# A change to a kernel

A Trainium2 kernel in Tile. Each change is traced through the code before it is run; then its result is given, and at the end why.

## The inputs

From the reference program:

~~~python
D_MODEL = 1024
BATCH = 1
SEQ = 256
DEPTH = 1
CHUNK = 64
Q_BLOCK = 128
EPS = 1e-6
MLSTM_HEADS = 4
MLSTM_HD = D_MODEL // MLSTM_HEADS
MLSTM_W = MLSTM_HEADS * MLSTM_HD
CONV_K = 4
DIFF_HEADS = 8
DIFF_HD = D_MODEL // (2 * DIFF_HEADS)
DIFF_W = DIFF_HEADS * 2 * DIFF_HD
RET_HEADS = 4
RET_HD = D_MODEL // RET_HEADS
RET_W = RET_HEADS * RET_HD
FFN_HIDDEN = -(-8 * D_MODEL // (3 * 256)) * 256
IN_SIZES = (MLSTM_W, MLSTM_W, MLSTM_W, MLSTM_W, MLSTM_HEADS, MLSTM_HEADS,
            DIFF_W, DIFF_W, DIFF_W,
            RET_W, RET_W, RET_W, RET_W,
            3 * D_MODEL)
N_IN = sum(IN_SIZES)
DEPTH_2 = 2
GRID_W = 64
CTX_LEN = 256
N_MIXERS = 2
N_A = (DEPTH_2 + 1) // 2
N_B = DEPTH_2 // 2
D_MIX = D_MODEL
CHUNK_2 = 128
CM_GROUPS = 8
CM_GROUP_DIM = D_MIX // CM_GROUPS
SSM_GROUP = 16
SSM_GROUPS = D_MIX // SSM_GROUP
SSM_STATE = 64
PEER_HEADS = 8
PEER_KEYS = 128
PEER_EXPERTS = PEER_KEYS * PEER_KEYS
PEER_TOPK = 16
PEER_DKEY = 512
PEER_DHALF = PEER_DKEY // 2
def setup_inputs(seed=0):
    out = dict(first_inputs(seed))
    for name, value in second_inputs(seed + 1).items():
        if name != "x":
            out[name + "_2"] = value
    return out
def setup_inputs(seed=0):
    import zlib
    import numpy as np
    out = dict(_drawn_inputs(seed))
    spreads = {}
    factors = {'ctx_2': 64.0,
     'c_ctx_2': 64.0,
     'ada_b_2': 4.336,
     'norm1_g_2': 8.0,
     'norm2_g_2': 8.0,
     'final_g_2': 7.388,
     'cm_ln_g_2': 8.0,
     'cm_ln_b_2': 8.0,
     'cm_b_s_2': 8.0,
     'ssm_lam_re_2': 64.0,
     'ssm_lam_im_2': 44.328,
     'ssm_log_step_2': 56.384,
     'ssm_b_re_2': 64.0,
     'ssm_b_im_2': 64.0,
     'ssm_c_re_2': 64.0,
     'ssm_c_im_2': 64.0,
     'peer_w_q_2': 5.151,
     'peer_keys_2': 5.132,
     'peer_u_2': 5.716,
     'peer_v_2': 5.097}
    for name, (base, spread) in spreads.items():
        noise = np.random.default_rng([zlib.crc32(name.encode()), seed]).standard_normal(out[name].shape)
        drawn = base * np.exp(spread * noise) if base else spread * noise
        out[name] = __import__('jax').numpy.asarray(drawn.astype(out[name].dtype))
    for name, factor in factors.items():
        out[name] = (out[name] * factor).astype(out[name].dtype)
    return out
~~~

## The kernel

This version passes the check below. Parts that the changes do not touch are left out, as marked.

~~~python
import math
from contextlib import ExitStack
import numpy as np
import concourse.bass as bass
import concourse.tile as tile
from concourse import bacc, mybir
from concourse._compat import with_exitstack
from concourse.bass_utils import run_bass_kernel_spmd
F32 = mybir.dt.float32
F32R = mybir.dt.float32r
I32 = mybir.dt.int32
U32 = mybir.dt.uint32
AF = mybir.ActivationFunctionType
ALU = mybir.AluOpType
AX = mybir.AxisListType
P = 128
S = 256
D = 1024
KD = 8
NT = 2
EPS = 1e-6
BIG = 3.0e38
FH = 22
LOW = 10**7
SPLB = 3
POOL1 = (1, 4, 7, 10, 13)
ACT1 = (2, 6, 11)
EVAC_V = ()
GAT = 3
UNITS = 12
CAND = [(0, 1, 16), (1, 1, 8), (2, 2, 5), (4, 4, 3), (8, 8, 1)]
NCAND = sum(r * n for _, r, n in CAND)
class Weights:
    def __init__(self, c, src, n, size=4096):
        self.per = n // 2
        self.tiles = []
        self.n = 2048 // self.per
        for h in range(2):
            lo, hi = h * 2048, min(size, (h + 1) * 2048)
            if lo >= hi:
                break
            t = c.wp.tile([P, 2048], F32, tag="w", name="w")
            c.nc.sync.dma_start(t[:, : hi - lo], src[:, lo:hi])
            self.tiles.append(t)
    def __getitem__(self, i):
        j = i % self.per
        return self.tiles[i // self.per][:, j * self.n : (j + 1) * self.n]
    def rows(self, i, n):
        j = i % self.per
        return self.tiles[i // self.per][:, j * self.n : (j + n) * self.n]
class Ctx:
    def __init__(self, tc, I, pools):
        self.tc = tc
        self.nc = tc.nc
        self.I = I
        self.__dict__.update(pools)
        self.flip = 0
        self.lo_turn = 0
        self.lo_pool = 0.0
    def clone(self, **pools):
        c = Ctx(self.tc, self.I, {})
        c.__dict__.update(self.__dict__)
        c.__dict__.update(pools)
        return c
    def low(self):
        return self.tc.high_priority(-LOW)
    def ps(self, pool=None):
        return (pool or self.psum).tile([P, 512], F32, tag="b", name="psb")
    def w(self, src, n, size=4096):
        return Weights(self, src, n, size)
    def half(self):
        return self.tmp.tile([P, 512], F32, tag="half", name="half")
    def setup(self):
        nc, I, pers = self.nc, self.I, self.pers
        def load(name, shape):
            t = pers.tile(shape, F32, name=name)
            nc.scalar.dma_start(t, I[name])
            return t
        cv = pers.tile([P, KD, 2], F32, name="cvec")
        nc.sync.dma_start(cv, I["cvec"])
        self.sc = pers.tile([P, KD, 2], F32, name="sc")
        nc.scalar.activation(self.sc, cv, AF.Silu)
        self.sc4 = pers.tile([P, KD, 4], F32R, name="sc4")
# ... lines 84 to 110 left out
    def rstd(self, ss, n, width):
        nc = self.nc
        r = self.sm.tile([P, width], F32, tag=f"rstd{width}", name="rstd")
        nc.vector.tensor_scalar(r, ss, 1.0 / n, EPS, ALU.mult, ALU.add)
        nc.scalar.activation(r, r, AF.Sqrt)
        nc.vector.reciprocal(r, r)
        return r
    def sumsq(self, parts):
        nc = self.nc
        ss = self.sm.tile([P, NT, 2], F32, tag="ss", name="ss")
        for t in range(NT):
            for cc in range(2):
                nc.scalar.activation(self.half(), parts[t][cc], AF.Square, accum_out=ss[:, t, cc : cc + 1])
        s1 = self.sm.tile([P, NT], F32, tag="s1", name="s1")
        nc.vector.tensor_tensor(s1, ss[:, :, 0], ss[:, :, 1], ALU.add)
        return s1
# ... lines 127 to 146 left out
    def rows_scaled(self, src, r, t, cc):
        xh = self.half()
        sv = src[:, t, cc * 512 : (cc + 1) * 512]
        self.flip ^= 1
        if self.flip:
            self.nc.scalar.mul(xh, sv, r[:, t : t + 1])
        else:
            self.nc.vector.tensor_scalar(xh, sv, r[:, t : t + 1], None, ALU.mult)
        return xh
# ... lines 156 to 173 left out
    def norm_h3(self, pool, src, scale, bias=None, perm=False):
        hh, hl = (pool.tile([P, KD, S], F32R, tag=f"hs{j}", name=f"hs{j}") for j in range(2))
        def put(t, cc, full):
            o = (slice(None), slice(4 * cc, 4 * cc + 4), slice(t * P, (t + 1) * P))
            self.nc.scalar.copy(hh[o], full)
            self.nc.vector.tensor_tensor(hl[o], full, hh[o].bitcast(F32), ALU.subtract)
        self.norm_feat(src, scale, bias, put, perm)
        return hh, hl
    def transpose_h3(self, pool, src, tags, scale=None):
        nc = self.nc
        hh, hl = (pool.tile([P, KD, S], F32R, tag=t, name=t) for t in tags)
# ... lines 185 to 201 left out
    def split(self, src, pool=None, tag="sp", n=1024, bufs=SPLB):
        nc = self.nc
        pool = pool or self.spl
        hi = pool.tile([P, n], F32R, tag=tag + "h", name=tag + "h", bufs=bufs)
        lo = pool.tile([P, n], F32R, tag=tag + "l", name=tag + "l", bufs=bufs)
# ... lines 207 to 214 left out
    def mm_tok(self, ps, w, hT, t):
        for k in range(KD):
            self.nc.tensor.matmul(ps, hT[:, k, t * P : (t + 1) * P], w[k], start=k == 0, stop=k == KD - 1)
# ... lines 218 to 232 left out
    def mm3_feat(self, ps, block, h3):
        hh, hl = h3
        mm = self.nc.tensor.matmul
        wh, wl = self.split(block)
        for k in range(KD):
            ks = slice(k * P, (k + 1) * P)
            mm(ps, wh[:, ks], hh[:, k, :], start=k == 0, stop=False)
            mm(ps, wh[:, ks], hl[:, k, :], start=False, stop=False)
            mm(ps, wl[:, ks], hh[:, k, :], start=False, stop=k == KD - 1)
    def bcast_row(self, pool, src, n, tag):
        t = pool.tile([P, n], F32, tag=tag, name=tag)
        self.nc.scalar.dma_start(t, src.partition_broadcast(P))
        return t
def first_norm(c, x, pool):
    g = pool.tile([P, 4, KD], F32, name="gains")
    c.nc.scalar.dma_start(g, c.I["norm_gains_t"])
    return g, c.norm_h3(pool, x, g[:, 0, :])
def first_block(c, x, g, h3, hp, fill):
    nc, I = c.nc, c.I
    tc = c.tc
    with ExitStack() as ctx:
        b1 = ctx.enter_context(tc.tile_pool(name="b1", bufs=1))
        conv = b1.tile([P, 16, 4], F32, name="conv")
        nc.scalar.dma_start(conv, I["conv_t"])
        wg = b1.tile([P, KD, 8], F32, name="wg")
        nc.scalar.dma_start(wg, I["w_gate"])
        gbi = b1.tile([4, 1], F32, name="gbi")
        gbf = b1.tile([4, 1], F32, name="gbf")
        nc.scalar.dma_start(gbi, I["gate_bias"][0])
        nc.scalar.dma_start(gbf, I["gate_bias"][1])
        y = b1.tile([P, NT, D], F32, name="y")
        def gates(branch):
            sgs = []
            for cc in range(2):
                gs = c.mm3_tok(c.w(I["w_in_t"][10 + 2 * branch + cc], KD), h3, c.psum2)
                for t in range(NT):
                    sg = b1.tile([P, 512], F32, tag="sg", name="sg", bufs=4)
                    nc.scalar.activation(sg, gs[t], AF.Sigmoid)
                    sgs.append(sg)
            return sgs
        def gated(branch, sgs, o3, first):
            for cc in range(2):
                os_ = c.mm3_tok(c.w(I["w_branch_t"][branch, cc], KD), o3)
                for t in range(NT):
                    sg, po = sgs[cc * 2 + t], os_[t]
                    ys = y[:, t, cc * 512 : (cc + 1) * 512]
                    if first:
                        nc.vector.tensor_tensor(ys, sg, po, ALU.mult)
                    else:
                        nc.vector.tensor_tensor(sg, sg, po, ALU.mult)
                        nc.vector.tensor_tensor(ys, ys, sg, ALU.add)
        def tok_out(i, dst, func=None):
            for cc in range(2):
                outs = c.mm3_tok(c.w(I["w_in_t"][i + cc], KD), h3)
                for t in range(NT):
                    dst(t, cc, outs[t])
        def feat_out(i, dst):
            for cc in range(2):
                wt = c.w(I["w_in_f"][i + cc], 4)
                for f in range(4):
                    ps = c.ps()[:, :S]
                    c.mm3_feat(ps, wt[f], h3)
                    dst(cc * 4 + f, ps)
        sgs = gates(0)
        with tc.tile_pool(name="ml", bufs=1) as ml:
            pg = c.ps()
            pf = c.ps()
            wgs = c.split(wg.rearrange("p k j -> p (k j)"), ml, "wg", 64, 1)
            wgh, wgl = (w.rearrange("p (k j) -> p k j", k=KD) for w in wgs)
            for js, o in ((slice(0, 4), pg[:4, :S]), (slice(4, 8), pf[:4, :S])):
                for k in range(KD):
                    nc.tensor.matmul(o, wgh[:, k, js], h3[0][:, k, :], start=k == 0, stop=False)
                    nc.tensor.matmul(o, wgh[:, k, js], h3[1][:, k, :], start=False, stop=False)
                    nc.tensor.matmul(o, wgl[:, k, js], h3[0][:, k, :], start=False, stop=k == KD - 1)
            gi = ml.tile([4, S], F32, name="gi")
            zf = ml.tile([4, S], F32, name="zf")
            nc.vector.tensor_scalar(gi, pg[:4, :S], gbi, None, ALU.add)
            nc.vector.tensor_scalar(zf, pf[:4, :S], gbf, None, ALU.add)
            az = ml.tile([4, S], F32, tag="az", name="az")
# ... lines 312 to 314 left out
            lf = ml.tile([4, S], F32, name="lf")
            nc.vector.scalar_tensor_tensor(lf, zf, 0.0, az, ALU.min, ALU.subtract)
            ones = ml.tile([4, S], F32, name="ones4")
# ... lines 318 to 331 left out
            gt = ml.tile([P, NT, 2, 4], F32, name="gt")
            nc.vector.tensor_copy(gt.rearrange("p t a h -> p (t a h)"), pt[:, : NT * 8])
            causal = ml.tile([P, P], F32, name="causal")
            nc.scalar.dma_start(causal, I["causal"])
            qk = [ml.tile([P, KD, S], F32, tag=f"mqk{j}", name=f"mqk{j}") for j in range(2)]
            for j in range(2):
                def conv_silu(f, ps, j=j):
                    wv = conv[:, j * 8 + f, :]
                    a = ml.tile([P, S], F32, tag="cv", name="cv", bufs=2)
                    nc.vector.tensor_scalar(a, ps, wv[:, 3:4], None, ALU.mult)
                    for s in range(1, 4):
                        nc.vector.scalar_tensor_tensor(
                            a[:, s:], ps[:, : S - s], wv[:, 3 - s : 4 - s], a[:, s:], ALU.mult, ALU.add
                        )
                    nc.scalar.activation(qk[j][:, f, :], a, AF.Silu)
                feat_out(2 * j, conv_silu)
            v = ml.tile([P, NT, 4, 260], F32, name="mv")
            nc.vector.memset(v[:, :, :, 256:260], 1.0)
            def put_v(t, cc, ps):
                c.evac(v[:, t, 2 * cc : 2 * cc + 2, :256], ps.rearrange("p (h e) -> p h e", h=2))
            tok_out(0, put_v)
            so = ml.tile([P, NT, D], F32, name="so")
            tok_out(2, lambda t, cc, ps: nc.scalar.activation(so[:, t, cc * 512 : (cc + 1) * 512], ps, AF.Sigmoid))
            num = y
            den = ml.tile([P, NT, 4], F32, name="den")
            ssq = ml.tile([P, NT, 4], F32, name="ssq")
            for h in range(4):
                pm = c.ps()
                nc.tensor.matmul(pm[:, :S], c.ident[:4, h : h + 1].to_broadcast([4, P]), mu, start=True, stop=True)
                sw = ml.tile([P, NT, S], F32, tag="sw", name="sw", bufs=2)
                for st in range(NT):
                    t0 = st * P
                    n = S - t0
                    e = ml.tile([P, S], F32, tag="ew", name="ew", bufs=2)
# ... lines 366 to 387 left out
            dn = ml.tile([P, NT, 4], F32, name="dn")
# ... lines 389 to 402 left out
        with tc.tile_pool(name="rt", bufs=1) as rt:
            qT = rt.tile([P, KD, S], F32, tag="rq", name="rq")
            kT = rt.tile([P, KD, S], F32, tag="rk", name="rk")
            feat_out(8, lambda f, ps: c.evac(qT[:, f, :], ps))
            feat_out(10, lambda f, ps: c.evac(kT[:, f, :], ps))
            v = rt.tile([P, NT, D], F32, name="rv")
            tok_out(6, lambda t, cc, ps: c.evac(v[:, t, cc * 512 : (cc + 1) * 512], ps))
            so = rt.tile([P, NT, D], F32, name="rso")
            tok_out(8, lambda t, cc, ps: nc.scalar.activation(so[:, t, cc * 512 : (cc + 1) * 512], ps, AF.Silu))
            ssq = rt.tile([P, NT, 4], F32, name="rssq")
            num = rt.tile([P, NT, D], F32, name="rnum")
            for h in range(4):
                sw = rt.tile([P, NT, S], F32, tag="rsw", name="rsw", bufs=2)
                decay = rt.tile([P, S], F32, tag="decay", name="decay", bufs=2)
# ... lines 417 to 444 left out
        with ExitStack() as dctx:
            df0 = dctx.enter_context(tc.tile_pool(name="df0", bufs=1))
            df = df0
            sub = df.tile([P, 1], F32, name="sub")
            nc.scalar.dma_start(sub, I["diff_subln_t"])
            ls = df.tile([P, 2], F32, name="ls")
            nlam = df.tile([P, 1], F32, name="nlam")
            LAM_INIT = 0.8 - 0.6 * math.exp(-0.3 * 0)
            with tc.tile_pool(name="lm", bufs=1) as lm:
                lmb = lm.tile([P, 4, 64], F32, name="lmb")
                nc.scalar.dma_start(lmb, I["diff_lambda"].partition_broadcast(P))
                pr = lm.tile([P, 2, 64], F32, name="pr")
# ... lines 457 to 461 left out
            df = dctx.enter_context(tc.tile_pool(name="df", bufs=1))
            dist = df.tile([P, 384], F32, name="dist")
            nc.scalar.dma_start(dist, I["diff_dist"])
            qT = df.tile([P, KD, S], F32, tag="dq", name="dq")
            kT = df.tile([P, KD, S], F32, tag="dk", name="dk")
            feat_out(4, lambda f, ps: c.evac(qT[:, f, :], ps))
            feat_out(6, lambda f, ps: c.evac(kT[:, f, :], ps))
            v = df.tile([P, NT, D], F32, name="dv")
            tok_out(4, lambda t, cc, ps: c.evac(v[:, t, cc * 512 : (cc + 1) * 512], ps))
            ssq = df.tile([P, NT, 8], F32, name="dssq")
            num = df.tile([P, NT, D], F32, name="dnum")
            for h in range(8):
                slope = 2.0 ** (-8.0 * (h + 1.0) / 8)
                s = df.tile([P, 2, 384], F32, tag="ds", name="ds", bufs=2)
# ... lines 476 to 484 left out
                mx = c.sm.tile([P, NT, 2], F32, tag="mx", name="mx")
                sm = c.sm.tile([P, NT, 2], F32, tag="smx", name="smx")
# ... lines 487 to 497 left out
                a = df.tile([P, 384], F32, tag="da", name="da", bufs=2)
# ... lines 499 to 505 left out
                aT = df.tile([P, 384], F32, tag="daT", name="daT", bufs=2)
# ... lines 507 to 527 left out
        ob = ctx.enter_context(tc.tile_pool(name="ob", bufs=1))
        gb = ob.tile([P, 2, D], F32, name="gb")
        for j in range(2):
            nc.scalar.dma_start(gb[:, j, :], I["norm_gains"][2 * j + 1 : 2 * j + 2, :].partition_broadcast(P))
        def add_norm(acc, j):
            r = c.rstd(c.sumsq(acc), D, NT)
            for t in range(NT):
                for cc in range(2):
                    cs = slice(cc * 512, (cc + 1) * 512)
                    tt = c.half()
                    nc.vector.scalar_tensor_tensor(tt, acc[t][cc], r[:, t : t + 1], gb[:, j, cs], ALU.mult, ALU.mult)
                    nc.vector.tensor_tensor(x[:, t, cs], x[:, t, cs], tt, ALU.add)
# ... lines 540 to 545 left out
        add_norm(acc, 0)
        h3 = c.norm_h3(hp, x, g[:, 2, :])
        acc = [[c.ps() for _ in range(2)] for _ in range(NT)]
        fh = {}
        SKEW = 1
        with tc.tile_pool(name="ff", bufs=1) as fp:
            for i in range(FH + SKEW):
                if i < FH:
                    if i % 2 == 0:
                        wi = c.w(I["w_ffn_in_f"][i // 2], 4)
                    ps = c.ps(c.psum2)
                    for a in range(2):
                        c.mm3_feat(ps[:, a * S : (a + 1) * S], wi[2 * (i % 2) + a], h3)
                    sl = fp.tile([P, S], F32, tag="fg", name="fg", bufs=2)
# ... lines 560 to 570 left out
def acc_mm(c, acc, a3, b3, first, last):
    for t in range(NT):
        ts_ = slice(t * P, (t + 1) * P)
        for j, (a, b) in enumerate(((a3[0], b3[0]), (a3[0], b3[1]), (a3[1], b3[0]))):
            for cc in range(2):
                c.nc.tensor.matmul(
                    acc[t][cc], a[:, ts_], b[:, cc * 512 : (cc + 1) * 512],
                    start=first and j == 0, stop=last and j == 2,
                )
def modulation(c, layer, modT, chunks, parts=False):
    nc, I = c.nc, c.I
    n = 4 if parts else 2
    for ch in chunks:
        wt = c.w(I["ada_w_t"][layer, ch], KD)
        ps = c.ps()
        if parts:
            for k2 in range(KD // 2):
                for j, w in enumerate(c.split(wt.rows(2 * k2, 2))):
                    for kk in range(2):
                        k = 2 * k2 + kk
                        nc.tensor.matmul(
                            ps[:4, :], c.sc4[:, k, :], w[:, kk * 512 : (kk + 1) * 512],
                            start=k == 0 and j == 0, stop=k == KD - 1 and j == 1,
                        )
        else:
            for k in range(KD):
                nc.tensor.matmul(ps[:2, :], c.sc[:, k, :], wt[k], start=k == 0, stop=k == KD - 1)
        row = c.half()[:n, :]
        c.evac(row, ps[:n, :], eng=None if parts else "a")
        pt = c.ps()
        for b in range(4):
            nc.tensor.transpose(pt[:, b * n : (b + 1) * n], row[:, b * P : (b + 1) * P], c.ident[:n, :n])
        m = modT[:, ch * 4 : ch * 4 + 4, :]
        bias = c.adab[:, layer, ch * 4 : ch * 4 + 4]
        pv = pt[:, : 4 * n].rearrange("p (b j) -> p b j", b=4)
        if parts:
            nc.vector.tensor_tensor(m, pv[:, :, 0:4:2], bias.unsqueeze(2).to_broadcast([P, 4, 2]), ALU.add)
            nc.vector.tensor_tensor(m, m, pv[:, :, 1:4:2], ALU.add)
        else:
            for b in range(4):
                c.evac(m[:, b, :], pv[:, b, :], bias=bias[:, b : b + 1], eng="a")
def norm_scale(c, modT, j, which, gain):
    a = c.pers.tile([P, KD], F32, tag="nscale", name="nscale", bufs=4)
    i = 1 if which == 0 else 4
    c.nc.vector.scalar_tensor_tensor(a, modT[:, i * 8 : i * 8 + 8, j], 1.0, gain, ALU.add, ALU.mult)
    i -= 1
    return a, modT[:, i * 8 : i * 8 + 8, j]
def gate_bcast(c, modT, j, which, pool, tag="gate"):
    nc = c.nc
    i = 2 if which == 0 else 5
    g = pool.tile([P, D], F32, tag=tag, name="gate", bufs=1)
    for half in range(2):
        ps = c.ps()
        for b in range(4):
            col = modT[:, i * 8 + half * 4 + b, j : j + 1].to_broadcast([P, P])
            nc.tensor.matmul(ps[:, b * P : (b + 1) * P], col, c.ident, start=True, stop=True)
        c.evac(g[:, half * 512 : (half + 1) * 512], ps)
    return g
def gated_add(c, x, gate, t, cc, val):
    nc = c.nc
    cs = slice(cc * 512, (cc + 1) * 512)
    tt = c.half()
    nc.vector.tensor_tensor(tt, val, gate[:, cs], ALU.mult)
    nc.vector.tensor_tensor(x[:, t, cs], x[:, t, cs], tt, ALU.add)
def chunk_mixer(c, hp, h3, x, gate):
    nc, I = c.nc, c.I
    with c.tc.tile_pool(name="cm", bufs=1) as cm:
        lng = c.bcast_row(cm, I["cm_ln"][0:1, :], D, "lng")
        lnb = c.bcast_row(cm, I["cm_ln"][1:2, :], D, "lnb")
        ws = cm.tile([P, 8, P], F32, name="ws")
        nc.scalar.dma_start(ws, I["cm_w_s_t"])
        bs = cm.tile([P, 8], F32, name="bs")
        nc.scalar.dma_start(bs, I["cm_b_s_t"])
        u = cm.tile([P, NT, D], F32, name="cu")
        v = cm.tile([P, NT, D], F32, name="cv")
# ... lines 646 to 650 left out
        mv = cm.tile([P, NT, 2], F32, name="cmv")
        r = cm.tile([P, NT], F32, name="cmr")
        for t in range(NT):
            st = c.sm.tile([P, 2, 6], F32, tag="bn", name="bn")
# ... lines 655 to 679 left out
        for cc in range(2):
            outs = c.mm3_tok(c.w(I["cm_w_out_t"][cc], KD), u3)
            for t in range(NT):
                gated_add(c, x, gate, t, cc, outs[t])
def fuse_keys(c, layer, pool):
    nc, I = c.nc, c.I
    md = c.dram.tile([4, P, 4096], F32, name=f"wqk{layer}")
    for h in range(8):
        wt = c.w(I["wq_t"][layer, h], 2)
        dst = md[h // 2].rearrange("p (k j m) -> p k j m", k=KD, j=4)
        for a in range(2):
            ks = pool.tile([P, 2, P], F32, tag="ks", name="ks", bufs=2)
            nc.sync.dma_start(ks, I["keys_t"][layer, h, :, a])
            st = pool.tile([P, KD, P], F32, tag="mst", name="mst", bufs=1)
            wv = wt[a].rearrange("p (t d) -> p t d", t=2)
            for k4 in range(2):
                ps = c.ps()
                for b in range(4):
                    k = 4 * k4 + b
                    for kt in range(2):
                        nc.tensor.matmul(
                            ps[:, b * P : (b + 1) * P], wv[:, kt, k * P : (k + 1) * P], ks[:, kt, :],
                            start=kt == 0, stop=kt == 1,
                        )
                nc.scalar.copy(st[:, 4 * k4 : 4 * k4 + 4, :], ps.rearrange("p (b m) -> p b m", b=4))
            nc.scalar.dma_start(dst[:, :, 2 * (h % 2) + a, :], st)
    return md
def peer_route(c, md, h3, pool, side=None):
    nc, I = c.nc, c.I
    ids = pool.tile([P, NT, P], F32, tag="pids", name="pids")
    gts = pool.tile([P, NT, P], F32, tag="pgts", name="pgts")
    with c.tc.tile_pool(name="rt", bufs=2, side=side) as rp:
        for hp in range(4):
            outs = c.mm3_tok(c.w(md[hp], KD), h3)
            v16 = rp.tile([P, 2, 4, 16], F32, tag="v16", name="v16")
            i16 = rp.tile([P, 2, 4, 16], U32, tag="i16", name="i16")
# ... lines 716 to 723 left out
            cand = rp.tile([P, 4, NCAND], F32, tag="cand", name="cand")
            cid = rp.tile([P, 4, NCAND], F32, tag="cid", name="cid")
# ... lines 726 to 735 left out
            top = rp.tile([P, 4, 16], F32, tag="top", name="top")
            ti = rp.tile([P, 4, 16], U32, tag="ti", name="ti")
# ... lines 738 to 741 left out
            for b in range(4):
                eq = rp.tile([P, 16, NCAND], F32, tag="eq", name="eq")
# ... lines 744 to 750 left out
            ex = rp.tile([P, 4, 16], F32, tag="ex", name="ex")
            nc.vector.tensor_tensor(ex, top, top[:, :, 0:1].to_broadcast([P, 4, 16]), ALU.subtract)
            nc.scalar.activation(ex, ex, AF.Exp)
            sm = rp.tile([P, 4], F32, tag="gsum", name="gsum")
# ... lines 755 to 762 left out
def top16(c, s, v, i, pool, n):
    nc = c.nc
    s2 = pool.tile([P, P], F32, tag="s2", name="s2")
    nc.vector.max(v[:, 0:8], s)
    nc.vector.match_replace(s2[:, :n], v[:, 0:8], s, -BIG)
    nc.vector.max_index(i[:, 0:8], v[:, 0:8], s)
    nc.vector.max(v[:, 8:16], s2[:, :n])
    nc.vector.max_index(i[:, 8:16], v[:, 8:16], s2[:, :n])
def peer_sparse(c, h, idx, gts, x, gate, sp, units, more):
    nc, I = c.nc, c.I
    act = sp.tile([P, NT, P], F32, name="act")
    def gather(tab, t, s):
        gt = sp.tile([P, D], F32, tag="gat", name="gat", bufs=GAT)
        nc.gpsimd.indirect_dma_start(
            out=gt, out_offset=None, in_=tab, in_offset=bass.IndirectOffsetOnAxis(ap=idx[:, t, s : s + 1], axis=0)
        )
        return gt
    for t in range(NT):
        acc = sp.tile([P, D], F32, tag="pacc", name="pacc")
        nc.vector.memset(acc, 0.0)
        for hd in range(8):
# ... lines 784 to 795 left out
            for s in range(hd * 16, hd * 16 + 16):
                gt = gather(I["peer_v_rows"], t, s)
                nc.vector.scalar_tensor_tensor(acc, gt, act[:, t, s : s + 1], acc, ALU.mult, ALU.add)
        g = gate(sp, "gat_g")
        for cc in range(2):
            gated_add(c, x, g, t, cc, acc[:, cc * 512 : (cc + 1) * 512])
GQ = 8
NQ = P // GQ
RES = 2
NB = 16
def peer_dense(c, layer, h3, md, x, gate, hp, fill=None, between=None, ahead=0):
    nc, I = c.nc, c.I
    tc = c.tc
    with ExitStack() as ctx:
        pg = ctx.enter_context(tc.tile_pool(name="pg", bufs=1))
        c.lo_pool = 0.5
        gt = pg.tile([P, RES, NB, GQ, 16], F32, name="gq")
        spill = c.dram.tile([NQ - RES, P, NB, GQ * 16], F32, name=f"gspill{layer}")
        sl = pg.tile([P, 4, S], F32, name="slots")
        pd = ctx.enter_context(tc.tile_pool(name="pd", bufs=1))
        with tc.tile_pool(name="pi", bufs=1) as pi:
            ids, gts = peer_route(c, md, h3, pi)
            with tc.tile_pool(name="pk", bufs=1) as pk:
                ii = pk.tile([P, NT, P], I32, name="ii")
                nc.vector.tensor_copy(ii, ids)
                k12 = pk.tile([P, 2, NT, P], I32, name="k12")
                nc.vector.tensor_scalar(k12[:, 0], ii, 7, None, ALU.logical_shift_right)
                nc.vector.tensor_scalar(k12[:, 1], ii, 127, None, ALU.bitwise_and)
                kf = pk.tile([P, 2, NT, P], F32, name="kf")
# ... lines 825 to 833 left out
        po2 = ctx.enter_context(tc.tile_pool(name="po2", bufs=2))
        with tc.tile_pool(name="pr", bufs=1) as pr:
            for nb in range(NB):
                stg = pr.tile([P, NQ - RES, GQ, 16], F32, tag="gstg", name="gstg", bufs=2)
                for n4 in range(4):
                    ps = c.ps()
                    n0 = nb * 16 + n4 * 4
                    o2 = po2.tile([P, 4, P], F32, tag="o2", name="o2")
# ... lines 842 to 845 left out
                    for i in range(4):
                        n = n0 + i
                        o1 = pr.tile([P, P], F32, tag="o1", name="o1", bufs=6)
# ... lines 849 to 866 left out
        if between is not None:
            between(po2.tile([P, 4, P], F32, tag="o2", name="o2"))
        acc = [[c.ps() for _ in range(2)] for _ in range(NT)]
        NBLK = P
        SKEW = 2
        wsp = {}
        A = {}
        def up(k):
            nonlocal ub
            if k % 4 == 0:
                ub = c.w(I["peer_u_t"][layer, k // 4], 4)
            ps = c.ps(c.psum2)[:, :S]
            c.mm3_feat(ps, ub[k % 4], h3)
            w = pd.tile([P, S], F32, tag="pw", name="pw", bufs=2 + ahead)
            nc.scalar.activation(w, ps, AF.Gelu_apprx_tanh)
            A[k] = w
        def mid(k):
            q = k // GQ
            G = gt[:, q % RES]
            if k % GQ == 0 and q >= RES:
                nc.sync.dma_start(G, spill[q - RES].rearrange("p b (k n) -> p b k n", k=GQ))
            w = A.pop(k)
            wv = w.rearrange("p (b n) -> p b n", b=NB)
            nc.vector.tensor_tensor(wv, wv, G[:, :, k % GQ, :], ALU.mult)
            wsp[k] = c.split(w, pd, "ws", S, SKEW + 1)
        def down(k):
            nonlocal vb
            if k % 4 == 0:
                vb = c.w(I["peer_v_t"][layer, k // 4], 4)
            acc_mm(c, acc, wsp.pop(k), c.split(vb[k % 4]), k == 0, k == NBLK - 1)
# ... lines 897 to 899 left out
                up(k)
            if 0 <= k - ahead < NBLK:
                mid(k - ahead)
            if k - ahead - SKEW >= 0:
                down(k - ahead - SKEW)
        g = gate(pg)
        for t in range(NT):
            for cc in range(2):
                gated_add(c, x, g, t, cc, acc[t][cc])
TWO_PI = 2.0 * math.pi
CW1 = 6.28125
# ... lines 911 to 914 left out
MAGIC = 12582912.0
NP = 4
NS = 32 // NP
def ssm_build(c, pool, sb):
    nc, I, tc = c.nc, c.I, c.tc
    A1 = pool.tile([P, 32, 2, 2], F32, name="A1")
    A2 = pool.tile([P, 32, 2, 2], F32, name="A2")
    md = c.dram.tile([NS // 2, P, NP * 1024], F32, name="ssm_m")
    gd = c.dram.tile([NS, P, NP * 512], F32, name="ssm_g")
    td = c.dram.tile([P, 4096], F32, name="ssm_t")
    eng = nc.gpsimd
    W = 64
    par = sb.tile([P, 3, W], F32, name="par")
    nc.scalar.dma_start(par, I["ssm_par"])
    lr, li = par[:, 0], par[:, 1]
    dsk = sb.tile([P, 32], F32, name="dsk")
    nc.scalar.dma_start(dsk, I["ssm_d_t"])
    def small(name):
        return sb.tile([P, W], F32, name=name)
    def tt(o, a, bb, op):
        eng.tensor_tensor(o, a, bb, op)
    step, mag, phi, k, r, t1, t2 = (small(f"s{i}") for i in range(7))
    xi = sb.tile([P, W], I32, name="xi")
    def exp(o, x, n, q):
# ... lines 939 to 950 left out
        nc.vector.tensor_tensor(o, o, xi.bitcast(F32), ALU.mult)
    exp(step, par[:, 2], t1, t2)
    tt(mag, lr, step, ALU.mult)
    nc.vector.tensor_copy(phi, mag)
    exp(mag, phi, t1, t2)
    tt(phi, li, step, ALU.mult)
    nc.vector.tensor_scalar(k, phi, 1.0 / TWO_PI, MAGIC, ALU.mult, ALU.add)
# ... lines 958 to 967 left out
    pw = sb.tile([P, 5, 2, W], F32, name="pw")
# ... lines 969 to 972 left out
    cr, ci = small("cr"), small("ci")
    tt(t1, lr, lr, ALU.mult)
    tt(t2, li, li, ALU.mult)
    tt(den, t1, t2, ALU.add)
    nc.vector.reciprocal(den, den)
    nc.vector.tensor_scalar(am1, ar, -1.0, None, ALU.add)
    tt(t1, am1, lr, ALU.mult)
    tt(t2, ai, li, ALU.mult)
    tt(cr, t1, t2, ALU.add)
    tt(cr, cr, den, ALU.mult)
    tt(t1, ai, lr, ALU.mult)
    tt(t2, am1, li, ALU.mult)
    tt(ci, t1, t2, ALU.subtract)
    tt(ci, ci, den, ALU.mult)
    def cmul(ore, oim, xr, xi, yr, yi, w1, w2):
        tt(w1, xr, yr, ALU.mult)
        tt(w2, xi, yi, ALU.mult)
        tt(ore, w1, w2, ALU.subtract)
        tt(w1, xr, yi, ALU.mult)
        tt(w2, xi, yr, ALU.mult)
        tt(oim, w1, w2, ALU.add)
    for n in (2, 3, 4):
        cmul(pw[:, n, 0], pw[:, n, 1], pw[:, n - 1, 0], pw[:, n - 1, 1], ar, ai, t1, t2)
    for j in range(2):
        src = pw[:, 4, j].rearrange("p (d q) -> p q d", d=2)
# ... lines 998 to 1003 left out
    mt = sb.tile([P, NP, 2, 2, 4, 2, 16], F32, name="mt")
    gb = sb.tile([P, NP, 2, 2, 5, 2, 16], F32, name="gb")
# ... lines 1006 to 1008 left out
    for q in range(NS):
        b = sb.tile([P, 2, 2, NP, 16], F32, tag="sbb", name="sbb", bufs=2)
        cc_ = sb.tile([P, 2, 2, NP, 16], F32, tag="scc", name="scc", bufs=2)
        nc.scalar.dma_start(b, I["ssm_b_t"][q])
        nc.scalar.dma_start(cc_, I["ssm_c_t"][q])
        def bc(v):
            v = v.rearrange("p (d q) -> p d q", d=2)[:, :, q * NP : (q + 1) * NP]
            return v.unsqueeze(3).to_broadcast(shp)
        w1 = sb.tile(shp, F32, tag="w1", name="w1", bufs=2)
        w2 = sb.tile(shp, F32, tag="w2", name="w2", bufs=2)
        cur = None
        for n in range(4):
            nx = sb.tile([P, 2, 2, NP, 16], F32, tag="pb", name="pb", bufs=2)
            if n == 0:
                cmul(nx[:, 0], nx[:, 1], bc(cr), bc(ci), b[:, 0], b[:, 1], w1, w2)
            else:
                cmul(nx[:, 0], nx[:, 1], cur[:, 0], cur[:, 1], bc(ar), bc(ai), w1, w2)
            cur = nx
            for d in range(2):
                ti = 3 - n if d == 0 else n
                for g2 in range(2):
                    hp = slice(g2 * 64, g2 * 64 + 64)
                    for ri in range(2):
                        c.evac(mt[hp, :, d, ri, ti, g2, :], cur[hp, ri, d], eng="a")
        cur = None
        for n in range(5):
            nx = sb.tile([P, 2, 2, NP, 16], F32, tag="pb", name="pb", bufs=2)
# ... lines 1036 to 1038 left out
            else:
                cmul(nx[:, 0], nx[:, 1], cur[:, 0], cur[:, 1], bc(ar), bc(ai), w1, w2)
            cur = nx
            for d in range(2):
                bi = n if d == 0 else 4 - n
                for g2 in range(2):
                    hp = slice(g2 * 64, g2 * 64 + 64)
                    nc.scalar.copy(gb[hp, :, d, 0, bi, g2, :], cur[hp, 0, d])
                    nc.scalar.mul(gb[hp, :, d, 1, bi, g2, :], cur[hp, 1, d], -1.0)
        ms = sb.tile([P, NP, 4, P], F32, tag="ms", name="ms", bufs=2)
        ts_ = sb.tile([P, NP, 4, 32], F32, tag="ts", name="ts")
# ... lines 1050 to 1067 left out
        rep = sb.tile([P, NP, 2, 2, 4, 32], F32, tag="ms", name="rep", bufs=2)
# ... lines 1069 to 1099 left out
    return A1, A2, md, gd, td
def ssm_inject(c, uT, Sx, mats):
    for q in range(16):
        m = mats(q).rearrange("p (a j m) -> p a j m", a=2, j=4)
        ps = c.ps()
        for a in range(2):
            for j in range(4):
                c.nc.tensor.matmul(
                    ps[:, (a * 4 + j) * 64 : (a * 4 + j + 1) * 64], m[:, a, j, :], uT[:, 2 * q + a, :], start=True, stop=True
                )
        c.evac(Sx[:, 2 * q : 2 * q + 2].rearrange("p a d r j -> p (a d r j)"), ps, eng="a")
def _view(t, off, dims):
    ap = list(t.ap)
    return bass.AP(t.tensor, t.offset + off, [list(ap[0])] + [list(d) for d in dims])
def at_step(t, f, b):
    return _view(t, f, [[256, 32], [128 + b - f, 2], [64, 2]])
def at_step_swapped(t, f, b):
    return _view(t, f + 64, [[256, 32], [128 + b - f, 2], [-64, 2]])
def _steps(nc, A, cur, swapped, s, out, t1, t2):
    tt = nc.vector.tensor_tensor
    hs = [slice(0, 16), slice(16, 32)]
    for h in hs:
        tt(t1[:, h], A[0][:, h], cur[:, h], ALU.mult)
    tt(t2, A[1], swapped, ALU.mult)
    for h in hs:
        tt(t1[:, h], t1[:, h], s[:, h], ALU.add)
    for h in hs:
        tt(out[:, h], t1[:, h], t2[:, h], ALU.add)
def ssm_scan_x(c, mats, Sx, H):
    for i in range(63):
        t1 = c.sm.tile([P, 32, 2, 2], F32, tag="st1", name="st1", bufs=2)
        t2 = c.sm.tile([P, 32, 2, 2], F32, tag="st2", name="st2", bufs=2)
        b = 63 - i
        _steps(
            c.nc, mats[:2], at_step(H, i, b), at_step_swapped(H, i, b), at_step(Sx, i, b), at_step(H, i + 1, b - 1), t1, t2
        )
def ssm_scan_ctx(c, pool, mats, Sx, last):
    nc = c.nc
    cur = None
    for i in range(64):
        s = at_step(Sx, i, 63 - i)
        out = last if i == 63 else pool.tile([P, 32, 2, 2], F32, tag="sst", name="sst", bufs=2)
        if i == 0:
            nc.vector.tensor_copy(out, s)
        else:
            t1 = pool.tile([P, 32, 2, 2], F32, tag="st1", name="st1", bufs=2)
            t2 = pool.tile([P, 32, 2, 2], F32, tag="st2", name="st2", bufs=2)
            _steps(nc, mats[:2], cur, _view(cur, 1, [[4, 32], [2, 2], [-1, 2]]), s, out, t1, t2)
        cur = out
def ssm_ctx(c, mats, modT, ctx, last, pool):
    nc, I = c.nc, c.I
    a, b = norm_scale(c, modT, 1, 0, c.ng[:, 1, 0, :])
    hT = pool.tile([P, KD, S], F32, tag="big", name="chT")
    c.norm_feat(
        ctx, a, b, lambda t, cc, f: c.evac(hT[:, 4 * cc : 4 * cc + 4, t * P : (t + 1) * P], f, eng="a"), perm=True
    )
    uT = pool.tile([P, 32, 64], F32, name="cuT")
    def load(src):
        w = pool.tile([P, 1024], F32, tag="cw", name="cw", bufs=2)
        nc.sync.dma_start(w, src)
        return w
    for cc in range(2):
        for t in range(NT):
            ps = c.ps()
            for k in range(KD):
                if k % 2 == 0:
                    w = load(I["ssm_w_in_t"][cc][:, k * 512 : (k + 2) * 512])
                nc.tensor.matmul(
                    ps, hT[:, k, t * P : (t + 1) * P], w[:, (k % 2) * 512 : (k % 2 + 1) * 512],
                    start=k == 0, stop=k == KD - 1,
                )
            u = c.half()
            c.evac(u, ps, eng="a")
            nc.vector.transpose(uT[:, cc * 16 : (cc + 1) * 16, t * 32 : (t + 1) * 32], u)
    Sx = pool.tile([P, 32, 2, 2, 64], F32, tag="big", name="cSx")
    ssm_inject(c, uT, Sx, lambda q: load(mats[2][q // 4][:, (q % 4) * 1024 : (q % 4 + 1) * 1024]))
    ssm_scan_ctx(c, pool, mats, Sx, last)
def ssm_mixer(c, mats, modT, x, last, fill, gate):
    nc, I = c.nc, c.I
    with ExitStack() as out:
        sx = out.enter_context(c.tc.tile_pool(name="sx", bufs=1))
        uT = sx.tile([P, 32, 64], F32, name="suT")
        with c.tc.tile_pool(name="sn", bufs=1) as sn:
            a, b = norm_scale(c, modT, 0, 0, c.ng[:, 1, 0, :])
            h3 = c.norm_h3(sn, x, a, b, perm=True)
            for cc in range(2):
                outs = c.mm3_tok(c.w(I["ssm_w_in_t"][cc], KD), h3)
# ... lines 1187 to 1190 left out
        sz = out.enter_context(c.tc.tile_pool(name="sz", bufs=1, side="right"))
        with c.tc.tile_pool(name="sy", bufs=1) as sy:
            Sx = sy.tile([P, 32, 2, 2, 64], F32, name="Sx")
            wm = {}
            def minj(q):
                if q % 4 == 0:
                    wm[0] = c.w(mats[2][q // 4], 4)
                return wm[0][q % 4]
            ssm_inject(c, uT, Sx, minj)
            H = sz.tile([P, 32, 2, 2, 64], F32, name="Hx")
            y = sz.tile([64, 4, D], F32, name="sy")
            nc.vector.tensor_copy(at_step(H, 0, 63), last)
            fill()
            ssm_scan_x(c, mats, Sx, H)
            yv = y.rearrange("p t (q m) -> p q t m", m=32)
            tm = c.w(mats[4], 32)
            for q in range(NS):
                ps = c.ps()
                gm = c.w(mats[3][q], 2, NP * 512).tiles[0].rearrange("p (a j m) -> p a j m", a=NP, j=4)
                for a in range(NP):
                    pr = q * NP + a
# ... lines 1212 to 1218 left out
        with c.tc.tile_pool(name="so", bufs=1) as so:
            y3 = [so.tile([P, KD, S], F32R, name=f"y3{j}") for j in range(2)]
            for k2 in range(KD // 2):
# ... lines 1222 to 1228 left out
                for kk in range(2):
# ... lines 1230 to 1232 left out
                    nc.vector.tensor_tensor(o[1], i, o[0].bitcast(F32), ALU.subtract)
            g = gate(so)
            for cc in range(2):
                pg = c.mm3_tok(c.w(I["ssm_w_out_t"][2 + cc], KD), y3)
                sgs = []
                for t in range(NT):
                    sg = so.tile([P, 512], F32, tag="ssg", name="ssg", bufs=2)
                    nc.scalar.activation(sg, pg[t], AF.Sigmoid)
                    sgs.append(sg)
                pv = c.mm3_tok(c.w(I["ssm_w_out_t"][cc], KD), y3)
# ... lines 1243 to 1246 left out
def tile_block(ctx: ExitStack, tc: tile.TileContext, I, out):
    nc = tc.nc
    pool = lambda name, bufs, **k: ctx.enter_context(tc.tile_pool(name=name, bufs=bufs, **k))
    pers = pool("pers", 1)
    PS = bass.MemoryType.PSUM
    c = Ctx(
        tc, I,
        dict(
            pers=pers, wp=pool("wp", 5), sm=pool("sm", 4), tmp=pool("tmp", 4), spl=pool("spl", 1),
            psum=pool("ps", 5, space=PS), psum2=pool("ps2", 2, space=PS),
            dram=pool("dram", 1, space=bass.MemoryType.DRAM),
        ),
    )
    c.setup()
    x = pers.tile([P, NT, D], F32, name="x")
    nc.scalar.dma_start(x, I["x"].rearrange("(t p) d -> p t d", p=P))
    xc = pers.tile([P, NT, D], F32, name="xc")
    nc.scalar.dma_start(xc, I["ctx"].rearrange("(t p) d -> p t d", p=P))
    last = pers.tile([P, 32, 2, 2], F32, name="last")
    bg = c.clone(psum=pool("ps3", 1, space=PS), tmp=pool("tmp2", 1))
    mod0, mod1 = (pers.tile([P, 48, 2], F32, name=f"mod{i}") for i in range(2))
    modulation(c, 0, mod0, range(12), True)
    with tc.tile_pool(name="sb", bufs=1, side="right") as sb:
        with c.low():
            mats = ssm_build(bg.clone(psum=c.psum2), pers, sb)
        with tc.tile_pool(name="c0", bufs=1) as p:
            a, b = norm_scale(c, mod0, 1, 0, c.ng[:, 0, 0, :])
            chunk_mixer(c, p, c.norm_h3(p, xc, a, b), xc, gate_bcast(c, mod0, 1, 0, p))
        lside = ExitStack()
        b0 = lside.enter_context(tc.tile_pool(name="b0", bufs=1))
        gains, x3 = first_norm(c, x, b0)
        with tc.tile_pool(name="fk", bufs=1) as p:
            md0 = fuse_keys(c, 0, p)
    rside = ExitStack()
    sp = rside.enter_context(tc.tile_pool(name="sp", bufs=1, side="right"))
    idx = sp.tile([P, NT, P], I32, name="idx")
    gts = sp.tile([P, NT, P], F32, name="gts")
    h = sp.tile([P, NT, D], F32, name="htok")
    with tc.tile_pool(name="c1", bufs=1, side="right") as p:
        a, b = norm_scale(c, mod0, 1, 1, c.ng[:, 0, 1, :])
        h3 = [p.tile([P, KD, S], F32R, name=f"hs{j}") for j in range(2)]
        def put(t, cc, full):
            o = (slice(None), slice(4 * cc, 4 * cc + 4), slice(t * P, (t + 1) * P))
            nc.scalar.copy(h3[0][o], full)
            nc.vector.tensor_tensor(h3[1][o], full, h3[0][o].bitcast(F32), ALU.subtract)
            ps = c.ps()
            for k in range(4):
                nc.tensor.transpose(ps[:, k * P : (k + 1) * P], full[:, k, :], c.ident)
            c.evac(h[:, t, cc * 512 : (cc + 1) * 512], ps)
        c.norm_feat(xc, a, b, put)
        ids, g0 = peer_route(c, md0, h3, p, "right")
        nc.vector.tensor_copy(idx, ids)
        nc.vector.tensor_copy(gts, g0)
    idx_later = []
    sparse = peer_sparse(
        bg, h, idx, gts, xc, lambda pl, tag: gate_bcast(bg, mod0, 1, 1, pl, tag), sp, UNITS, lambda: idx_later[0]
    )
    with c.low():
# ... lines 1305 to 1307 left out
    def mod_later():
        modulation(c.clone(psum=c.psum2), 1, mod1, range(4))
    first_block(c, x, gains, x3, b0, mod_later)
    lside.close()
# ... lines 1312 to 1318 left out
    with tc.tile_pool(name="x0", bufs=1) as p:
        a, b = norm_scale(c, mod0, 0, 0, c.ng[:, 0, 0, :])
        chunk_mixer(c, p, c.norm_h3(p, x, a, b), x, gate_bcast(c, mod0, 0, 0, p))
    c.lo_pool = 0.5
    def ssm_c(room):
        i = room.bitcast(I32).rearrange("p a b -> p (a b)")[:, : NT * P].rearrange("p (t s) -> p t s", t=NT)
        nc.vector.tensor_copy(i, idx)
        idx_later.append(i)
        with c.low():
            for _ in sparse:
                pass
        rside.close()
        sc = rside.enter_context(tc.tile_pool(name="sc", bufs=1, side="right"))
        ssm_ctx(bg.clone(tmp=sc), mats, mod1, xc, last, sc)
    def keys_later():
        p = rside.enter_context(tc.tile_pool(name="fk", bufs=1, side="right"))
        later["md1"] = fuse_keys(c.clone(psum=c.psum2), 1, p)
    with tc.tile_pool(name="x1", bufs=1) as p:
        a, b = norm_scale(c, mod0, 0, 1, c.ng[:, 0, 1, :])
        peer_dense(c, 0, c.norm_h3(p, x, a, b), md0, x, lambda pl: gate_bcast(c, mod0, 0, 1, pl), p, keys_later, ssm_c, 3)
    rside.close()
    ssm_mixer(
        c, mats, mod1, x, last, lambda: modulation(c.clone(psum=c.psum2), 1, mod1, range(4, 12)),
        lambda p: gate_bcast(c, mod1, 0, 0, p),
    )
    md1 = later["md1"]
    with tc.tile_pool(name="x3", bufs=1) as p:
        a, b = norm_scale(c, mod1, 0, 1, c.ng[:, 1, 1, :])
        peer_dense(c, 1, c.norm_h3(p, x, a, b), md1, x, lambda pl: gate_bcast(c, mod1, 0, 1, pl), p, None, None, 40)
    with tc.tile_pool(name="fin", bufs=1) as p:
        fg = c.bcast_row(p, I["final_g"], D, "fg")
        r = c.rstd(c.sumsq([[x[:, t, cc * 512 : (cc + 1) * 512] for cc in range(2)] for t in range(NT)]), D, NT)
        ov = out.rearrange("(t p) d -> p t d", p=P)
        for t in range(NT):
            o = p.tile([P, D], F32, tag="o", name="o", bufs=2)
            nc.vector.scalar_tensor_tensor(o, x[:, t, :], r[:, t : t + 1], fg, ALU.mult, ALU.mult)
            nc.sync.dma_start(ov[:, t, :], o)
def kernel(**inputs):
    inputs = {k: np.asarray(v) for k, v in inputs.items()}
    arrays = {**constants(), **first_layout(inputs), **second_layout(inputs)}
    nc = bacc.Bacc("TRN2", target_bir_lowering=False, num_devices=1)
    I = {
        k: nc.dram_tensor(k, v.shape, mybir.dt.from_np(v.dtype), kind="ExternalInput").ap() for k, v in arrays.items()
    }
    out = nc.dram_tensor("out", (S, D), F32, kind="ExternalOutput").ap()
    with tile.TileContext(nc, schedule_with_timeline_sim=True) as tc:
        tile_block(tc, I, out)
    r = run_bass_kernel_spmd(nc, [arrays], core_ids=[0])
    return np.asarray(r.results[0]["out"]).reshape(1, S, D)
def _kt(w, n=512):
    K, N = w.shape
    a = w.reshape(K // P, P, N // n, n).transpose(2, 1, 0, 3)
    return np.ascontiguousarray(a.reshape(N // n, P, (K // P) * n))
def _fk(w):
    K, N = w.shape
    a = w.reshape(KD, P, N // 512, 4, P).transpose(2, 1, 3, 0, 4)
    return np.ascontiguousarray(a.reshape(N // 512, P, 4096))
def _by_pairs(v):
    return np.ascontiguousarray(v.reshape(P, 2, 2, NS, NP, 16).transpose(3, 0, 1, 2, 4, 5))
def _vec(v):
    a = np.asarray(v)
    a = a.reshape(a.shape[:-1] + (-1, P))
    return np.ascontiguousarray(np.moveaxis(a, -1, 0))
def constants():
# ... lines 1383 to 1402 left out
    c["iota128"] = np.tile(np.arange(P, dtype=f), (P, 1))
    c["pos"] = pos_embed()
    return c
def pos_embed():
    f = np.float32
    def sincos(pos, dim):
        omega = f(1.0) / (f(10000.0) ** (np.arange(dim // 2, dtype=f) / f(dim // 2)))
        ang = (pos[:, None] * omega[None, :]).astype(f)
        return np.concatenate([np.sin(ang), np.cos(ang)], axis=-1)
    r = np.repeat(np.arange(S // 64, dtype=f), 64)
    col = np.tile(np.arange(64, dtype=f), S // 64)
    return np.concatenate([sincos(r, D // 2), sincos(col, D // 2)], axis=-1).astype(f)
def second_layout(i):
# ... lines 1416 to 1438 left out
    def gp(a):
        a = a.reshape((2, 32, 2, 64) + a.shape[3:])
        a = np.moveaxis(a, (2, 3), (0, 1))
        return a.reshape((P,) + a.shape[2:])
# ... lines 1443 to 1450 left out
    o["ssm_d_t"] = np.tile(j["ssm_d"][0].reshape(32, 32).T, (4, 1))
# ... lines 1452 to 1478 left out
~~~

## The check

Each version is built for the chip and then run in the instruction-level simulator with its race detector on. The run must end, and the outputs must be finite and agree with the reference within bounds. A version can fail by a data race, a semaphore race, a deadlock, NaN or inf, wrong values, a read of memory that it has not written, or a refusal by the build. The simulator fills memory that was never written with NaN and refuses most reads of bytes that still belong to an earlier tile. Tile gives a tile its slot at its first write; tiles of one tag take their slots in the order in which the code first writes them, while other ready work may be reordered; a deadlock over slots is found when the kernel is built.

## Change 1, to the kernel above

~~~diff
--- before.py
+++ after.py
@@ -1144,7 +1144,10 @@
         else:
             t1 = pool.tile([P, 32, 2, 2], F32, tag="st1", name="st1", bufs=2)
             t2 = pool.tile([P, 32, 2, 2], F32, tag="st2", name="st2", bufs=2)
-            _steps(nc, mats[:2], cur, _view(cur, 1, [[4, 32], [2, 2], [-1, 2]]), s, out, t1, t2)
+            nc.vector.tensor_tensor(t1, mats[0], cur, ALU.mult)
+            nc.vector.tensor_tensor(t2, mats[1], _view(cur, 1, [[4, 32], [2, 2], [-1, 2]]), ALU.mult)
+            nc.vector.tensor_tensor(t1, t1, s, ALU.add)
+            nc.vector.tensor_tensor(out, t1, t2, ALU.add)
         cur = out
 def ssm_ctx(c, mats, modT, ctx, last, pool):
     nc, I = c.nc, c.I
@@ -1253,7 +1256,7 @@
         tc, I,
         dict(
             pers=pers, wp=pool("wp", 5), sm=pool("sm", 4), tmp=pool("tmp", 4), spl=pool("spl", 1),
-            psum=pool("ps", 5, space=PS), psum2=pool("ps2", 2, space=PS),
+            psum=pool("ps", 4, space=PS), psum2=pool("ps2", 2, space=PS),
             dram=pool("dram", 1, space=bass.MemoryType.DRAM),
         ),
     )
@@ -1263,7 +1266,7 @@
     xc = pers.tile([P, NT, D], F32, name="xc")
     nc.scalar.dma_start(xc, I["ctx"].rearrange("(t p) d -> p t d", p=P))
     last = pers.tile([P, 32, 2, 2], F32, name="last")
-    bg = c.clone(psum=pool("ps3", 1, space=PS), tmp=pool("tmp2", 1))
+    bg = c.clone(psum=pool("ps3", 2, space=PS), tmp=pool("tmp2", 1))
     mod0, mod1 = (pers.tile([P, 48, 2], F32, name=f"mod{i}") for i in range(2))
     modulation(c, 0, mod0, range(12), True)
     with tc.tile_pool(name="sb", bufs=1, side="right") as sb:
~~~

### Trace

1. The diff, in order.
 - `ssm_scan_ctx`: the `_steps` call becomes four full-width VectorE ops on `t1`, `t2`, `cur`, `s`, `out`. `ssm_scan_x` still calls `_steps`.
 - `tile_block`: pool `ps` (the `c.psum` pool, tag "b", [P,512] F32) goes from 5 slots to 4.
 - `tile_block`: pool `ps3` (the `bg.psum` pool, tag "b") goes from 1 slot to 2.

2. Scan arithmetic. `_steps` computed t1 = A0*cur over halves 0:16 and 16:32, t2 = A1*swapped, t1 += s, out = t1 + t2. The new ops do the same on all 32 rows with the same argument order. `mats[0]` and `mats[1]` are `A1` and `A2`, [P,32,2,2], the shape of `cur`, `t1`, `t2` and `out`.

3. Scan indices. `s = at_step(Sx, i, 63 - i)` has free dims [256,32], [128+63-2i,2], [64,2].
 - At i=1 the middle step is 189; at i=32 it is 127; at i=63 it is 65.
 - The largest element at i=63 is 63 + 31*256 + 65 + 64 = 8128, inside 32*256 = 8192.
 - All operands are in SBUF, with a partition dim and three free dims, as the t2 multiply already had. Writing t1 in place reads and writes the same elements in the same pattern.
 - At i=63 `out` is `last`, written whole. All four ops are ordered by Tile through `t1`, `t2` and `out`. Nothing is lost here.

4. PSUM space. One [P,512] F32 tile is 2048 bytes, one bank. Before: 5 + 2 + 1 = 8. After: 4 + 2 + 2 = 8. The Trainium skill's PSUM page gives 8 banks per partition, so the allocation fits.

5. Does `bg` misbehave with two slots? In `ssm_ctx` and `ssm_inject` each `c.ps()` is filled and then evacuated. A second slot only permits more overlap. Closed.

6. Which code holds many `c.psum` tiles at once? `first_block` allocates `acc = [[c.ps() for _ in range(2)] for _ in range(NT)]`, 4 tiles, for the feed-forward loop. Inside, `ps = c.ps(c.psum2)` uses the other pool, and `mod_later` clones with `psum=c.psum2`. The earlier `acc` is read in `add_norm(acc, 0)`, which takes no PSUM, and is released before the second set needs slots. The lines after the loop are partly left out. With 4 slots the printed part still fits.

7. `ssm_mixer`: `g = gate(so)` comes before `pg`. The 2 tiles of `pg` are read by the Sigmoid activations before the next cc needs more, and `pv` adds 2. At most 4 are live, if mm3_tok takes two per call as its uses suggest. `chunk_mixer` gets its gate as an evaluated argument, before its own matmuls.

8. `peer_dense`, layer 0. `acc` is again 4 tiles of `c.psum`, tag "b". The loop's `up` takes `c.ps(c.psum2)`; `down(0)` calls `acc_mm`, whose `start=True` matmuls are the first writes of all four. From then on the four accumulators fill all 4 slots of `ps`. The last matmuls come in `down(127)`.

9. Does anything need a fifth `ps` slot before the accumulators are read? After the loop comes `g = gate(pg)`, where gate is `lambda pl: gate_bcast(c, mod0, 0, 1, pl)` with the outer `c`, so it uses pool `ps`. `gate_bcast` does `ps = c.ps()` for half 0, then four matmuls into it and `c.evac(g[:, ...], ps)`.
 - Old: slots 0 to 3 hold acc and slot 4 serves both gate halves in turn.
 - New: the gate's half-0 tile needs one of the four acc slots.

10. When is an acc slot released? After its last accessor, `gated_add(c, x, g, t, cc, acc[t][cc])`, which does `tensor_tensor(tt, val, gate[:, cs], ALU.mult)`. For acc[0][0] that reads g[:, 0:512], written only by the evac of the gate's half-0 tile. That tile waits for a slot; all four acc tiles wait for `g`. The cycle is closed: gate matmul, acc release, gated_add, evac, gate matmul.

11. Can reordering avoid it? The gate's tile could have been placed before acc only if its first write came first, but tiles of one tag are first written in code order, and `down(0)` precedes `gate(pg)`. The left-out lines in `peer_dense` (loop head, and perhaps `fill`) cannot move the printed `g = gate(pg)` or release an acc tile that `gated_add` still reads. `keys_later` uses `psum2`, and `between` runs on `bg` before acc. No escape remains.

12. Weighing: the scan rewrite is equivalent, and the bank total stays 8. The slot shortage in `peer_dense` holds on every schedule, with layer 1 repeating it through `gate_bcast(c, mod1, 0, 1, pl)`. It should be met while Tile allocates slots, before any simulation. The forecast is a deadlock over the slots of pool `ps`, found at the build.

Verdict before the run: it deadlocks (chance of passing: 3 in 100).

### Result

The version deadlocked.

~~~text
DeadlockException: Deadlock detected!
Tile psb_24130 (needed by I-24131, InstMatmult from kernel.py::626) is waiting for a slot of tag 'b' of pool 'ps' (bufs=4); all of that tag's slots are held by psb_17199, psb_17200, psb_17201, psb_17202.
Tile w_24445 (needed by I-24446, InstDMACopy from kernel.py::43) is waiting for a slot of tag 'w' (without tag= or offset=, a tile's tag is its name) of pool 'wp' (bufs=5); all of that tag's slots are held by w_24243, w_24317, w_24319, w_24401, w_24403.
Tile sph_24295 (needed by I-24297, InstTensorCopy from kernel.py::207) is waiting for a slot of tag 'sph' (without tag= or offset=, a tile's tag is its name) of pool 'spl' (bufs=3); all of that tag's slots are held by sph_24247, sph_24263, sph_24279.
If the tiles on a line above must be live at the same time, raise bufs= for their tag or give some of them another tag.
  line 1367, in kernel: with tile.TileContext(nc, schedule_with_timeline_sim=True) as tc:
~~~

## Trying a fix

Steps 9 and 10 found this: `psb_24130` is the gate's half-0 tile and `psb_17199` to `psb_17202` are layer 0's `acc`, filling `bufs=4`. The `w` and `sph` lines follow from it. Taking the gate before `acc` in `peer_dense` frees its slot for both layers.

~~~diff
--- before.py
+++ after.py
@@ -867,4 +867,5 @@
         if between is not None:
             between(po2.tile([P, 4, P], F32, tag="o2", name="o2"))
+        g = gate(pg)
         acc = [[c.ps() for _ in range(2)] for _ in range(NT)]
         NBLK = P
@@ -903,5 +904,4 @@
             if k - ahead - SKEW >= 0:
                 down(k - ahead - SKEW)
-        g = gate(pg)
         for t in range(NT):
             for cc in range(2):
~~~

The gate's two PSUM tiles are now first written before the four accumulators, and their evacuations need nothing from `acc`, so four slots suffice. `g` stays in pool `pg`, whose tags do not change, and the modulation it reads is computed earlier for both layers. PSUM remains at 4 + 2 + 2 = 8 banks. The remaining risk is a left-out line of `ssm_mixer` that needs a fifth `ps` tile; its printed uses stop at four. Chance of passing: 88 in 100.

The patched version passed the check.

The pass confirms that four `ps` slots suffice once `gate` runs before `acc`; the patched version was not run on a chip. The patch cures the fault in `peer_dense` itself, so both calls are mended. It keeps the scan rewrite and the 4 + 2 split with 2 in `ps3`. It gives up only the gate's late place: `g` is now written before the loop and stays live through it.

## Why change 1 failed

The deciding rule, that a tile waits at its first write until a slot of its tag is free, comes from the check's description and the message; the circle comes from the code. Before the change the fifth slot protected these lines, serving both gate halves in turn while the accumulators stayed live. The message does not name the layer, but the waiting weight tiles are numbered after the gate's, and no weight load follows layer 1's gate.

On a chip. The build stops while the instructions are being ordered, so no program exists and nothing reaches a chip.

The trace in hindsight. The forecast was right, and by the true cause: steps 8 to 10 decided it. The scan indices recount: steps 189, 127 and 65, and 63 + 7936 + 65 + 64 = 8128. The banks still sum to 8.

Step 7 rested on the left-out `mm3_tok`, and steps 6 and 11 touched left-out lines of `first_block` and `peer_dense`. The patched version keeps the rewritten scan and the 4 + 2 + 2 split and passes, so those places raise no fault in the check.

To carry over. When a change lowers the slot count of a tag, count the tiles of that tag that are live together, such as accumulators across a loop, and look for any further tile of the tag that is first written after them but must be written before they can be released, helpers passed in as lambdas included. An unchanged bank total does not show that each pool still has enough slots.
